# A change to a kernel

A Trainium2 kernel in raw Bass. Each change is traced through the code before it is run; then its result is given, and at the end why.

## The inputs

From the reference program:

~~~python
D_MODEL = 1024
BATCH = 1
SEQ = 1024
DEPTH = 1
DEC_BATCH = 8
DEC_SEQ = 16
PAST_LEN = 1024
CHUNK = 64
D_MIX = D_MODEL
D_ATTN = D_MIX // 2
D_POOL = D_MIX - D_ATTN
HEAD_DIM = 64
N_Q_HEADS = D_ATTN // HEAD_DIM
N_KV_HEADS = 2
Q_PER_KV = N_Q_HEADS // N_KV_HEADS
D_KV = N_KV_HEADS * HEAD_DIM
WINDOW = 128
WIN_CHUNKS = WINDOW // CHUNK
ROPE_THETA = 10000.0
POOL_WINDOWS = (2, 4, 8, 16)
N_POOL_GROUPS = len(POOL_WINDOWS)
POOL_GROUP = D_POOL // N_POOL_GROUPS
POOL_HIST = max(POOL_WINDOWS) - 1
D_IN = D_ATTN + 2 * D_KV + D_ATTN + D_POOL + D_POOL
LN_EPS = 1e-5
DN_ALPHA = (2 * DEPTH) ** 0.25
DN_BETA = (8 * DEPTH) ** -0.25
NEG_INF = -1e30
kernel_name = "hybrid_swa_sink_pool_streaming_step"
_drawn_inputs = setup_inputs
def setup_inputs(seed: int = 0) -> dict:
    key = jax.random.key(seed)
    ks = jax.random.split(key, 16)
    f32 = jnp.float32
    rows = min(WINDOW, PAST_LEN)
    nrm = lambda k, s, sc: jax.random.normal(k, s, f32) * sc
    w_in = nrm(ks[7], (DEPTH, D_MODEL, D_IN), D_MODEL ** -0.5)
    v0 = D_ATTN + D_KV
    w_in = w_in.at[:, :, v0:v0 + D_KV].multiply(DN_BETA)
    return {
        "x_prompt": nrm(ks[0], (BATCH, SEQ, D_MODEL), 1.0),
        "x_sample": nrm(ks[1], (DEC_BATCH, DEC_SEQ, D_MODEL), 1.0),
        "cache_k": nrm(ks[2], (DEPTH, DEC_BATCH, rows, N_KV_HEADS, HEAD_DIM), 1.0),
        "cache_v": nrm(ks[3], (DEPTH, DEC_BATCH, rows, N_KV_HEADS, HEAD_DIM), DN_BETA),
        "state_pool": nrm(ks[4], (DEPTH, DEC_BATCH, POOL_HIST, D_POOL), 1.0),
        "c_prompt": nrm(ks[5], (BATCH, D_MODEL), 1.0),
        "c_sample": nrm(ks[6], (DEC_BATCH, D_MODEL), 1.0),
        "w_ada": nrm(ks[8], (DEPTH, D_MODEL, 3 * D_MODEL), 0.5 * D_MODEL ** -0.5),
        "b_ada": nrm(ks[9], (DEPTH, 3 * D_MODEL), 0.02),
        "w_in": w_in,
        "attn_sinks": nrm(ks[10], (DEPTH, N_Q_HEADS), 0.5),
        "w_pool": nrm(ks[11], (DEPTH, N_POOL_GROUPS, POOL_GROUP, POOL_GROUP), POOL_GROUP ** -0.5),
        "pool_scale": 1.0 + nrm(ks[12], (DEPTH, D_POOL), 0.1),
        "w_out": nrm(ks[13], (DEPTH, D_MIX, D_MODEL), DN_BETA * D_MIX ** -0.5),
        "ln_g": 1.0 + nrm(ks[14], (DEPTH, D_MODEL), 0.05),
        "ln_b": nrm(ks[15], (DEPTH, D_MODEL), 0.02),
    }
def setup_inputs(seed=0):
    import zlib
    import numpy as np
    out = dict(_drawn_inputs(seed))
    spreads = {}
    factors = {'state_pool': 5.01, 'attn_sinks': 8.0, 'pool_scale': 8.0, 'ln_b': 2.869}
    for name, (base, spread) in spreads.items():
        noise = np.random.default_rng([zlib.crc32(name.encode()), seed]).standard_normal(out[name].shape)
        drawn = base * np.exp(spread * noise) if base else spread * noise
        out[name] = __import__('jax').numpy.asarray(drawn.astype(out[name].dtype))
    for name, factor in factors.items():
        out[name] = (out[name] * factor).astype(out[name].dtype)
    return out
~~~

## The kernel

This version passes the check below. Parts that the changes do not touch are left out, as marked.

~~~python
import concourse.bass as bass
from concourse import mybir
import numpy as np
F32 = mybir.dt.float32
F32R = mybir.dt.float32r
ALU = mybir.AluOpType
ACT = mybir.ActivationFunctionType
AX = mybir.AxisListType
P = 128
D = 1024
SEQ = 1024
NSEQ = 8
LS = 16
TOK = SEQ + NSEQ * LS
KT = D // P
TILES = TOK // P
NCH = 3
CW = TOK // NCH
PW2 = SEQ - 2 * CW
HD = 64
QB = 64
NQ = 16
WIN = 128
# ... lines 24 to 27 left out
EPS = 1e-5
SCALE = HD ** -0.5
# ... lines 30 to 36 stand in the diff
GROUPS = [3, 2, 1, 0]
U_BLK = [10 + 2 * GROUPS.index(g) for g in range(4)]
# ... lines 39 to 45 stand in the diff
        units += [("k", 0, c), ("v", 0, c)]
    units += [("ga", j, c) for j in range(4) for c in range(NCH)]
# ... lines 48 to 62 left out
UNITS = unit_list()
NU = len(UNITS)
BLOCK_OF = {"k": [K_BLK], "v": [V_BLK], "ga": GA_BLK, "q": Q_BLK, "u": U_BLK, "gp": GP_BLK}
def block_of(n):
    kind, j, _ = UNITS[n]
    return BLOCK_OF[kind][j] if kind in BLOCK_OF else None
LAST_UNIT = {block_of(n): n for n in range(NU) if block_of(n) is not None}
FIRST_UNIT = {block_of(n): n for n in reversed(range(NU)) if block_of(n) is not None}
LAST_PROJ = max(LAST_UNIT.values())
FREED_BY_ACT = ("v", "u", "r")
def freed_count(n):
    act = UNITS[n][0] in FREED_BY_ACT
    return act, sum((UNITS[m][0] in FREED_BY_ACT) == act for m in range(n + 1))
def count(kinds, n):
    return sum(UNITS[m][0] in kinds for m in range(n + 1))
def unit_index(kind, j, c):
    return UNITS.index((kind, j, c))
# ... lines 80 to 90 stand in the diff
    nk = min(i + 1, 3) * QB
    return min(nk, WIN), max(nk - WIN, 0)
# ... lines 93 to 95 left out
NEW = WIN - QB
OUTPUTS = [(t, 512 * half, 512) for t in range(TILES) for half in range(2)]
OUTPUTS[-1:] = [(TILES - 1, 512, 256), (TILES - 1, 768, 256)]
# ... lines 99 to 105 stand in the diff
                histT, ln_g, ln_b, ident_d, sel_d, ebc_d, brow_d, cos_d, sin_d,
                y_out, kT_out, vT_out, upT_out, usT_out, kcT_out, vc_out):
    top = [nc.sbuf_base + 31 & ~31]
    def place(name, shape, dt=F32, at=None):
        size = 4
        for s in shape[1:]:
            size *= s
        if at is None:
            at = top[0]
            top[0] = (at + size + 31) & ~31
        return nc.alloc_sbuf_tensor_at(name, shape, dt, offset=at)
    def region(size):
        at = top[0]
        top[0] = (at + size + 31) & ~31
        return at
    r_h = region(2 * KT * TOK * 4)
    h_hi = place("h_hi", [P, KT, TOK], F32R, at=r_h)
    h_lo = place("h_lo", [P, KT, TOK], F32R, at=r_h + KT * TOK * 4)
# ... lines 124 to 141 stand in the diff
    vT = place("vT", [P, TOK], at=r_p)
# ... lines 143 to 149 stand in the diff
    rt2 = place("rt2", [P, 2, CW], at=r_u + 2 * CW * 4)
    cosT = place("cosT", [P, TOK], at=r_u + 4 * CW * 4)
# ... lines 152 to 157 left out
    w_raw = place("w_raw", [P, RAW, KT, P])
# ... lines 159 to 168 left out
    w_hi = place("w_hi", [P, 2, KT, P], F32R, at=r_hl)
    w_lo = place("w_lo", [P, 2, KT, P], F32R, at=r_hl + 2 * KT * P * 4)
    m_hi = place("m_hi", [P, 2, KT, P], F32R, at=r_hl)
    m_lo = place("m_lo", [P, 2, KT, P], F32R, at=r_hl + 2 * KT * P * 4)
    part = place("part", [P, 2, 512])
# ... lines 174 to 176 left out
    ident = place("ident", [P, P])
# ... lines 178 to 181 left out
    cpad = place("cpad", [P, KT, 32])
    bT = place("bT", [P, 24])
    shT = place("shT", [P, KT, 9])
    s1T = place("s1T", [P, KT, 9])
# ... lines 186 to 195 left out
    rstd = place("rstd", [P, 2 * TILES])
    nmr = place("nmr", [P, 2 * TILES])
# ... lines 198 to 207 left out
    proj_ps = nc.alloc_psum_tensor("proj_ps", [P, 3, 512], F32)
    s_ps = nc.alloc_psum_tensor("s_ps", [P, 2, 512], F32)
    t_ps = nc.alloc_psum_tensor("t_ps", [P, 2, 512], F32)
    o_ps = nc.alloc_psum_tensor("o_ps", [P, 512], F32)
    sem = nc.alloc_semaphore
# ... lines 213 to 219 stand in the diff
    ld_hist = sem("ld_hist"); ld_ln = sem("ld_ln")
    ld_xf = [sem(f"ld_xf{i}") for i in range(2)]
    st_y = [sem(f"st_y{i}") for i in range(2)]
# ... lines 223 to 235 stand in the diff
        return slice(CW * c, CW * (c + 1))
# ... lines 237 to 243 stand in the diff
        def _(sp):
            sp.dma_start(cT[:], cT_d).then_inc(ld_c, 16)
# ... lines 246 to 265 stand in the diff
            def load_kv(p):
                pair = slice(2 * p, 2 * p + 2)
                sp.dma_start(Ks[:, p], kcT[pair].rearrange("s p t -> p s t")).then_inc(ld_kv[p], 16)
                sp.dma_start(Vs[:, p], vc[pair].rearrange("s p d -> p s d")).then_inc(ld_kv[p], 16)
# ... lines 270 to 278 left out
            def store_u(s):
                g = GROUPS[s]
# ... lines 281 to 318 stand in the diff
            load_w(6)
            load_w(7)
            load_w(8)
            sp.wait_ge(rope_done, NCH)
            sp.dma_start(kT_out, kT[:, SEQ - WIN:TOK]).then_inc(st_k, 16)
            sp.wait_ge(act_free, NCH)
            sp.dma_start(vT_out, vT[:, SEQ - WIN:TOK]).then_inc(st_v, 16)
# ... lines 326 to 352 left out
            sp.wait_ge(unit_done, LAST_PROJ + 1)
            sp.dma_start(lnG[:], ln_g.to_broadcast([P, D])).then_inc(ld_ln, 16)
# ... lines 355 to 361 stand in the diff
                sp.dma_start(xf[:, t % 2, :], x_all[t]).then_inc(ld_xf[t % 2], 16)
# ... lines 363 to 365 left out
            last = TILES - 1
# ... lines 367 to 377 left out
        def _(pe):
            def ada(a, slices=range(KT)):
                if a < 4:
                    w = wada[a]
                else:
                    w = wada_late
# ... lines 384 to 398 stand in the diff
                pe.wait_ge(ada_evac, a + 1)
                if a:
                    pe.wait_ge(mod_done, a)
# ... lines 402 to 428 stand in the diff
                    dd = sB if j % 2 == 0 else sA
                    mm = pe.matmul(bank[:, 0:CW], wp[:, j, :], dd[:, cols(c)], start=True, stop=True)
                elif kind == "r":
                    pe.wait_ge(ld_brow, 16)
                    mm = pe.matmul(bank[:], ebc[:, j, :], part[:, c, :], start=True, stop=True)
# ... lines 434 to 462 stand in the diff
                    if m < 4:
                        c = 4 * m + i
                        w = P if c < NQ - 1 else QB
                        mm = pe.transpose(t_ps[0:w, m % 2, P * i:P * (i + 1)], vT[:, QB * c:QB * c + w], ident[:])
                    else:
                        t0 = SEQ + LS * (4 * (m - 4) + i)
                        mm = pe.transpose(t_ps[0:NEW + LS, m % 2, P * i:P * (i + 1)], vT[:, t0 - NEW:t0 + LS], ident[:])
# ... lines 470 to 570 left out
            def output(ms, k):
                for m in ms:
# ... lines 573 to 576 left out
                    pe.matmul(o, m_hi[:, t % 2, k, :], wo_lo[:, k, w], start=False, stop=False)
# ... lines 578 to 612 stand in the diff
                for i in SLOTS.get(n, []):
                    slot(i)
            pe.wait_ge(mhi_done, 1)
            pe.wait_ge(mlo_v, 1)
            wait_bank(NU)
            wait_bank(NU + 1)
# ... lines 619 to 624 left out
            for m in range(2, len(OUTPUTS)):
# ... lines 626 to 631 left out
                else:
                    pe.wait_ge(g_done, m - 2)
# ... lines 634 to 637 left out
        @block.scalar
# ... lines 639 to 660 stand in the diff
                    act.wait_ge(unit_done, LAST_UNIT[b - 2] + 1)
                act.activation(w_hi[:, b % 2], w_raw[:, b % RAW], ACT.Copy).then_inc(whi_done, 1)
            def evac_unit(n):
                kind, j, c = UNITS[n]
# ... lines 665 to 719 left out
            def mixed_high(t):
                act.wait_ge(mix_done, 2 * t + 2 if t < TILES - 1 else NSTEP)
                act.wait_ge(dve_free, freed_count(unit_index("z", GROUPS[3], t // 3))[1])
                if t >= 2:
                    act.wait_ge(y_done, 2 * (t - 1))
                act.activation(m_hi[:, t % 2], mixed[:, :, P * t:P * (t + 1)], ACT.Copy).then_inc(mhi_done, 1)
# ... lines 726 to 761 stand in the diff
            after = {7: 4, 11: 5}
            for n in range(6, NU):
# ... lines 764 to 787 left out
        def _(dve):
            steps = [0]
            def link(ins):
                steps[0] += 1
                ins.then_inc(dve_step, 1)
                dve.wait_ge(dve_step, steps[0])
            def stats(t, src):
                b = t % 2
                dve.bn_stats(bnst[:, b, 0:6], src[:, 0:512])
                link(dve.bn_stats(bnst[:, b, 6:12], src[:, 512:1024]))
                mean_var(t)
            def mean_var(t, pieces=2):
                b = t % 2
                link(dve.bn_aggr(mv[:, b, :], bnst[:, b, 0:6 * pieces]))
# ... lines 802 to 850 stand in the diff
                if kind in ("v", "u", "r"):
                    return
                if kind in ("k", "q"):
# ... lines 854 to 870 left out
                    last = dve.tensor_tensor(qP[:, nq * c:nq * c + pw // QB, j, :], a, b, ALU.add)
                    if c == 2:
                        a, b = (x[:, r, pw:CW].rearrange("p (s t) -> p s t", t=LS) for x in (rt1, rt2))
                        last = dve.tensor_tensor(qS[:, :, j, :], a, b, ALU.add)
                    last.then_inc(rope_done, 1)
                elif kind in ("ga", "gp"):
# ... lines 877 to 884 stand in the diff
                    dve.wait_ge(unit_done, n + 1)
                    dve.wait_ge(dve_free, freed_count(unit_index("gp", j, c))[1])
                    dst = mixed[:, 4 + j, cols(c)]
                    dve.scalar_tensor_tensor(dst, src, psc2[:, j:j + 1], dst, ALU.mult, ALU.mult).then_inc(dve_free, 1)
# ... lines 889 to 964 left out
            dve.memset(mhalf[:], -0.5).then_inc(consts_v, 1)
            dve.wait_ge(thc_done, 1)
            dve.scalar_tensor_tensor(cpad[:, :, 0:9], thc[:], 1.0, cT[:], ALU.add, ALU.mult).then_inc(c_done, 1)
            for m in range(HIST):
                last = dve.memset(invc[:, m:m + 1], 1.0 / (m + 1))
            link(last)
# ... lines 971 to 1009 stand in the diff
                if n == 9:
# ... lines 1011 to 1014 left out
                kind, j, c = UNITS[n]
# ... lines 1016 to 1029 left out
            for m, (t, w0, n) in enumerate(OUTPUTS):
                row = 0 if t < TILES - 1 else 1
                w = slice(w0, w0 + n)
                r = yr[:, t % 2, w]
                dve.wait_ge(y_done, m + 1)
# ... lines 1035 to 1041 stand in the diff
                dve.wait_ge(g_done, m + 1)
                dve.wait_ge(ld_xf[t % 2], 16 * (t // 2 + 1))
                dve.scalar_tensor_tensor(r, xf[:, t % 2, w], ALPHA, r, ALU.mult, ALU.add).then_inc(r_done, 1)
                dve.wait_ge(r_done, m + 1)
                size = 512 if t < TILES - 1 else 256
                for c in range(w0 // size, (w0 + n) // size):
                    last = dve.bn_stats(bnst[:, (TILES + t) % 2, 6 * c:6 * c + 6], yr[:, t % 2, size * c:size * (c + 1)])
# ... lines 1049 to 1062 left out
        def _(pool):
            steps = [0]
            def link(ins):
                steps[0] += 1
                ins.then_inc(pool_step, 1)
                pool.wait_ge(pool_step, steps[0])
            def inv_std(t):
                pool.wait_ge(stats_done, t + 1)
                power = pool.tensor_tensor(rstd[:, t:t + 1], veps[:, t:t + 1], mhalf[:], ALU.pow)
                if t < TILES:
                    link(power)
                    power = pool.tensor_tensor(nmr[:, t:t + 1], nmu[:, t:t + 1], rstd[:, t:t + 1], ALU.mult)
                power.then_inc(rstd_done, 1)
# ... lines 1076 to 1086 stand in the diff
                    pool.wait_ge(rope_done, 15)
                    link(pool.memset(uext[:, 0:HIST], 0.0))
                pool.wait_ge(act_free, freed_count(unit_index("u", g, 1 + part))[1])
# ... lines 1090 to 1094 left out
                for m in range(g + 1):
# ... lines 1096 to 1098 left out
                    ins = pool.tensor_tensor(dst[:, a:b], src[:, a:b], src[:, a - lag:b - lag], ALU.add)
# ... lines 1100 to 1103 left out
                    ins.then_inc(sum_done, 1)
            pool.wait_ge(consts_v, 1)
# ... lines 1106 to 1122 stand in the diff
                w_low(b)
# ... lines 1124 to 1138 left out
def projection_columns():
    perm = head_dims()
    pair = [np.r_[HD * j:HD * (j + 1), HD * (4 + j):HD * (5 + j)] for j in range(4)]
    qpair = [np.r_[HD * j + perm, HD * (4 + j) + perm] for j in range(4)]
    k = 512 + np.r_[perm, HD + perm]
    v = 640 + np.arange(P)
# ... lines 1145 to 1150 stand in the diff
    inv = (10000.0 ** (-np.arange(half) / half)).astype(np.float32)
    ang = (inv[:, None] * pos[None, :]).astype(np.float64)
# ... lines 1153 to 1156 left out
    ident = np.eye(P, dtype=np.float32)
# ... lines 1158 to 1167 left out
def kernel(x_prompt, x_sample, cache_k, cache_v, state_pool, c_prompt, c_sample, w_ada, b_ada, w_in, attn_sinks, w_pool,
# ... lines 1169 to 1171 left out
    A = np.asarray
    cos, sin, ident, sel, ebc = tables()
# ... lines 1174 to 1178 left out
    pair = np.concatenate([np.r_[HD * j:HD * (j + 1), HD * (4 + j):HD * (5 + j)] for j in range(4)])
    arrays = {
# ... lines 1181 to 1187 stand in the diff
        "pscale_d": A(pool_scale)[0].reshape(4, P).T,
        "sinkp_d": np.repeat(sinks.reshape(4, 2).T, QB, axis=0),
        "sinks_d": np.tile(np.repeat(sinks.reshape(2, 4).T, LS, axis=0), (2, 1)),
# ... lines 1191 to 1221 left out
~~~

## The check

Each version is built for the chip and then run in the instruction-level simulator with its race detector on. The run must end, and the outputs must be finite and agree with the reference within bounds. A version can fail by a data race, a semaphore race, a deadlock, NaN or inf, wrong values, a read of memory that it has not written, or a refusal by the build. The simulator fills memory that was never written with NaN and refuses most reads of bytes that still belong to an earlier tile.

## Change 1, to the kernel above

~~~diff
--- before.py
+++ after.py
@@ -30,7 +30,6 @@
 UE = HIST + SEQ
 UW = UE + NSEQ * (HIST + LS)
 UB = (UW + 7) // 8 * 8
-ADA = [0, 2, 1, 3, 4, 5]
 K_BLK, V_BLK = 0, 1
 GA_BLK = [2, 3, 4, 5]
 Q_BLK = [6, 7, 8, 9]
@@ -39,7 +38,7 @@
 GP_BLK = [11 + 2 * GROUPS.index(g) for g in range(4)]
 NBLK = 18
 RAW = 4
-XS = 6
+HX = 5
 def unit_list():
     units = []
     for c in range(NCH):
@@ -80,11 +79,15 @@
 GATES = [n for n in range(NU) if UNITS[n][0] in ("ga", "gp")]
 PLACES = [n for n in range(28, LAST_PROJ) if block_of(n) is not None] + [NU - 1] + [NU + m for m in range(1, 2 * TILES)]
 SLOTS = {PLACES[4 * s // 3]: [s] for s in range(NSTEP + 2)}
-H_ORDER = [(c, g) for pair in ((0, 1), (2, 3)) for c in range(2) for g in pair] + [(2, g) for g in range(4)]
-POOL_LOW = [(0, 0), (0, 2), (1, 2), (2, 0), (2, 2)]
-EARLY = 3
-def low_count(c, g):
-    return sum((x in POOL_LOW) == ((c, g) in POOL_LOW) for x in H_ORDER[:H_ORDER.index((c, g)) + 1])
+T_ORDER = [("p", c, k) for c in range(2) for k in range(4)] + [("p", c, k) for a in (4, 6) for c in range(2) for k in (a, a + 1)]
+T_ORDER += [("s", 2, 0)] + [("p", 2, k) for k in range(4)] + [("s", 2, 1)] + [("p", 2, k) for k in range(4, KT)]
+HI_ORDER = T_ORDER[:16] + [T_ORDER[m] for m in (17, 16, 18, 19, 20, 22, 21, 23, 24, 25)]
+LOW_ORDER = [x for x in T_ORDER if x[0] == "p"]
+SPARE_UNIT = 2
+BANK_BEFORE = {5: 3, 6: 0}
+DVE_LOW = 3
+def hi_count(x):
+    return HI_ORDER.index(x) + 1
 def keys_of(i):
     if i >= NQ:
         return WIN, LS
@@ -99,7 +102,7 @@
 POOL_WO = (3, 4)
 def wo_low_count(k):
     same = sum((x in POOL_WO) == (k in POOL_WO) for x in range(k + 1))
-    return NBLK + same if k in POOL_WO else same
+    return NBLK - DVE_LOW + same if k in POOL_WO else same
 def seconds(i):
     return sum(keys_of(s)[1] > 0 for s in range(i + 1))
 def hybrid_step(nc, x_all, cT_d, bT_d, w_ada, w_in, w_out, w_pool, pscale_d, sinkp_d, sinks_d, kcT, vc, kc_tail, vc_tail,
@@ -124,18 +127,18 @@
     wo_hi = place("wo_hi", [P, KT, D], F32R, at=r_h)
     wo_lo = place("wo_lo", [P, KT, D], F32R, at=r_h + KT * TOK * 4)
     r_mx = region(KT * TOK * 4)
-    xnT = place("xnT", [P, KT, TOK], at=r_mx)
+    xs = place("xs", [P, TILES, D], at=r_mx)
     mixed = place("mixed", [P, KT, TOK], at=r_mx)
     r_q = region(4 * TOK * 4)
     qP = place("qP", [P, NQ, 4, QB], at=r_q)
     qS = place("qS", [P, NSEQ, 4, LS], at=r_q + NQ * 4 * QB * 4)
-    xs = place("xs", [P, XS, D], at=r_q)
     wada_late = place("wada_late", [P, KT, 512], at=r_q)
     wada = [place(f"wada{i}", [P, KT, 512], at=r_h + o * TOK * 4) for i, o in enumerate((0, KT, KT // 2, KT + KT // 2))]
-    r_a = top[0]
+    r_v = top[0]
     Vc = place("Vc", [P, NQ, P])
+    hx = place("hx", [P, HX, CW], at=r_v)
+    assert HX * CW <= (NQ - 1) * P
     r_p = top[0]
-    assert r_q + XS * D * 4 <= r_p
     Pb = place("Pb", [P, 2, 4, 192])
     PT1 = place("PT1", [P, 512])
     PT2 = place("PT2", [P, 512])
@@ -143,7 +146,9 @@
     r_k = top[0]
     kT = place("kT", [P, TOK])
     th = place("th", [P, 2, CW])
+    r_ks = top[0]
     Ks = place("Ks", [P, NSP, 2, WIN])
+    hs = place("hs", [P, 2, KT // 2, P], at=r_ks)
     Vs = place("Vs", [P, NSP, 2, P])
     r_u = region(3 * UB * 4)
     rt1 = place("rt1", [P, 2, CW], at=r_u)
@@ -213,7 +218,7 @@
     ld_c = sem("ld_c"); ld_id = sem("ld_id"); ld_small = sem("ld_small"); ld_cs = sem("ld_cs"); ld_brow = sem("ld_brow")
     ld_ada = [[sem(f"ld_ada{i}_{h}") for h in range(2)] for i in range(4)]
     ld_late = sem("ld_late")
-    ld_x = [sem(f"ld_x{i}") for i in range(XS)]
+    ld_x = [sem(f"ld_x{i}") for i in range(TILES)]
     ld_w = [sem(f"ld_w{i}") for i in range(RAW)]
     ld_wo = [sem(f"ld_wo{k}") for k in range(KT)]
     ld_kv = [sem(f"ld_kv{i}") for i in range(NSP)]
@@ -223,13 +228,13 @@
     st_u = sem("st_u"); st_misc = sem("st_misc"); st_k = sem("st_k"); st_v = sem("st_v")
     ada_done = sem("ada_done"); sel_done = sem("sel_done"); xt_done = sem("xt_done"); unit_done = sem("unit_done")
     vt_done = sem("vt_done"); s_done = sem("s_done"); t_done = sem("t_done"); pv_done = sem("pv_done"); y_done = sem("y_done")
-    thc_done = sem("thc_done"); xn_done = sem("xn_done"); ada_evac = sem("ada_evac"); xte_hi = sem("xte_hi")
+    thc_done = sem("thc_done"); xn_done = sem("xn_done"); ada_evac = sem("ada_evac"); hs_done = sem("hs_done")
     hhi_done = sem("hhi_done"); whi_done = sem("whi_done"); act_free = sem("act_free"); th_done = sem("th_done")
     exp_done = sem("exp_done"); es_done = sem("es_done"); pt1_done = sem("pt1_done"); mhi_done = sem("mhi_done")
-    dve_step = sem("dve_step"); c_done = sem("c_done"); stats_done = sem("stats_done"); xte_lo = sem("xte_lo"); mod_done = sem("mod_done")
+    dve_step = sem("dve_step"); c_done = sem("c_done"); stats_done = sem("stats_done"); mod_done = sem("mod_done")
     hx_done = sem("hx_done"); hlo_v = sem("hlo_v"); dve_free = sem("dve_free"); rope_done = sem("rope_done")
     d_done = sem("d_done"); max_done = sem("max_done"); p_done = sem("p_done"); pt2_done = sem("pt2_done"); mix_done = sem("mix_done")
-    vte_done = sem("vte_done"); mlo_v = sem("mlo_v"); mlo_p = sem("mlo_p"); r_done = sem("r_done"); g_done = sem("g_done"); wlo_v = sem("wlo_v"); consts_v = sem("consts_v")
+    vte_done = sem("vte_done"); mlo_v = sem("mlo_v"); mlo_p = sem("mlo_p"); r_done = sem("r_done"); g_done = sem("g_done"); wlo_v = sem("wlo_v"); wlo_e = sem("wlo_e"); consts_v = sem("consts_v")
     pool_step = sem("pool_step"); rstd_done = sem("rstd_done"); wlo_done = sem("wlo_done"); hlo_p = sem("hlo_p"); sum_done = sem("sum_done")
     yb_done = sem("yb_done")
     def cols(c):
@@ -237,7 +242,12 @@
     def w_out_raw(k):
         return wo_raw[:, (NBLK + k) % RAW, :] if k < RAW else wo_rest[:, k - RAW, :]
     def unit_bank(n):
-        return s_ps[:, 0, :] if n == EARLY else proj_ps[:, n % 3, :]
+        return s_ps[:, 0, :] if n == SPARE_UNIT else proj_ps[:, 2 if n == SPARE_UNIT + 1 else n % 3, :]
+    def w_low_done(eng, b):
+        if b < DVE_LOW:
+            eng.wait_ge(wlo_e, b + 1)
+        else:
+            eng.wait_ge(wlo_done, b - DVE_LOW + 1)
     block = nc.Block()
     with block as block:
         @block.sync
@@ -246,20 +256,18 @@
             def load_ada(a):
                 for h in range(2):
                     k = slice(KT // 2 * h, KT // 2 * (h + 1))
-                    sp.dma_start(wada[a][:, k, :], w_ada[ADA[a]][:, k, :]).then_inc(ld_ada[a][h], 16)
+                    sp.dma_start(wada[a][:, k, :], w_ada[a][:, k, :]).then_inc(ld_ada[a][h], 16)
             def load_x(t):
-                if t >= XS:
-                    sp.wait_ge(xt_done, 2 * (t - XS + 1))
-                sp.dma_start(xs[:, t % XS, :], x_all[t]).then_inc(ld_x[t % XS], 16)
+                sp.dma_start(xs[:, t, :], x_all[t]).then_inc(ld_x[t], 16)
             def load_w(b):
                 if b >= RAW:
                     sp.wait_ge(whi_done, b - RAW + 1)
-                    sp.wait_ge(wlo_done, b - RAW + 1)
+                    w_low_done(sp, b - RAW)
                 sp.dma_start(w_raw[:, b % RAW], w_in[b]).then_inc(ld_w[b % RAW], 16)
             def load_w_out(k):
                 if k < RAW:
                     sp.wait_ge(whi_done, NBLK + k - RAW + 1)
-                    sp.wait_ge(wlo_done, NBLK + k - RAW + 1)
+                    w_low_done(sp, NBLK + k - RAW)
                 elif k == RAW:
                     sp.wait_ge(s_done, NQ)
                 sp.dma_start(w_out_raw(k), w_out[k]).then_inc(ld_wo[k], 16)
@@ -281,38 +289,37 @@
                 sp.wait_ge(act_free, freed_count(unit_index("u", g, NCH - 1))[1])
                 sp.dma_start(upT_out[g], uext[:, UE - HIST:UE]).then_inc(st_u, 16)
                 sp.dma_start(usT_out[g], samples_u()[:, :, LS:HIST + LS]).then_inc(st_u, 16)
-            load_ada(0)
             load_x(0)
+            load_x(1)
+            load_x(2)
             sp.dma_start(ident[:], ident_d).then_inc(ld_id, 16)
             sp.dma_start(sel[:], sel_d).then_inc(ld_id, 16)
             sp.dma_start(bT[:], bT_d).then_inc(ld_id, 16)
-            load_x(1)
-            load_x(2)
-            load_ada(1)
+            load_ada(0)
             load_w(0)
             load_w(1)
+            load_ada(1)
             load_x(3)
             load_x(4)
             load_x(5)
+            load_ada(2)
+            load_ada(3)
             load_x(6)
             load_x(7)
             load_x(8)
-            load_ada(2)
-            load_ada(3)
+            load_w(2)
             sp.dma_start(cosT[:], cos_d).then_inc(ld_cs, 16)
             sp.dma_start(sinT[:], sin_d).then_inc(ld_cs, 16)
-            load_w(2)
+            load_w(3)
             sp.dma_start(ebc[:], ebc_d).then_inc(ld_small, 16)
             sp.dma_start(wp[:], w_pool).then_inc(ld_small, 16)
             sp.dma_start(psc[:], pscale_d).then_inc(ld_small, 16)
             sp.dma_start(skp[:], sinkp_d).then_inc(ld_small, 16)
             sp.dma_start(sks[:], sinks_d).then_inc(ld_small, 16)
-            load_w(3)
-            sp.wait_ge(xt_done, 2 * TILES)
-            sp.dma_start(wada_late[:], w_ada[ADA[4]]).then_inc(ld_late, 16)
+            sp.dma_start(wada_late[:], w_ada[4]).then_inc(ld_late, 16)
             load_w(4)
             sp.wait_ge(ada_done, 5)
-            sp.dma_start(wada_late[:], w_ada[ADA[5]]).then_inc(ld_late, 16)
+            sp.dma_start(wada_late[:], w_ada[5]).then_inc(ld_late, 16)
             load_w(5)
             sp.wait_ge(ada_evac, 6)
             sp.dma_start(part[9:10, :, :], brow_d).then_inc(ld_brow, 16)
@@ -355,7 +362,7 @@
             sp.dma_start(lnB[:], ln_b.to_broadcast([P, D])).then_inc(ld_ln, 16)
             sp.wait_ge(whi_done, NBLK + KT)
             sp.wait_ge(wlo_v, KT - len(POOL_WO))
-            sp.wait_ge(wlo_done, NBLK + len(POOL_WO))
+            w_low_done(sp, NBLK + len(POOL_WO) - 1)
             for t in range(TILES):
                 if t >= 2:
                     sp.wait_ge(r_done, 2 * (t - 1))
@@ -384,15 +391,18 @@
                     pe.wait_ge(ld_late, 16 * (a - 3))
                 if a == 0:
                     pe.wait_ge(c_done, 1)
-                if a >= 2:
-                    pe.wait_ge(ada_evac, a - 1)
-                if a == 4:
-                    pe.wait_ge(act_free, freed_count(EARLY)[1])
+                if 1 <= a < 4:
+                    pe.wait_ge(ada_evac, a)
+                elif a == 4:
+                    pe.wait_ge(dve_free, freed_count(SPARE_UNIT)[1])
+                elif a == 5:
+                    pe.wait_ge(ada_evac, 4)
+                b = a % 2 if a >= 4 else 1
                 for k in slices:
                     if a < 4 and k % (KT // 2) == 0:
                         pe.wait_ge(ld_ada[a][k // (KT // 2)], 16)
                     g = 32 * (k % 4)
-                    mm = pe.matmul(s_ps[g:g + 32, a % 2, :], cpad[:, k, :], w[:, k, :], start=(k < 4), stop=(k >= 4), tile_position=(0, g))
+                    mm = pe.matmul(s_ps[g:g + 32, b, :], cpad[:, k, :], w[:, k, :], start=(k < 4), stop=(k >= 4), tile_position=(0, g))
                 if slices[-1] == KT - 1:
                     mm.then_inc(ada_done, 1)
             def select(a):
@@ -402,27 +412,60 @@
                 for m in range(4):
                     mm = pe.matmul(o_ps[:, 9 * m:9 * m + 9], part[:, a % 2, P * m:P * (m + 1)], sel[:], start=True, stop=True)
                 mm.then_inc(sel_done, 1)
-            def x_transpose(t):
-                pe.wait_ge(xn_done, t + 1)
-                if t == 0:
-                    pe.wait_ge(ld_id, 48)
-                for h in range(2):
-                    if t:
-                        pe.wait_ge(xte_hi if h else xte_lo, t)
-                    for k in range(4):
-                        mm = pe.transpose(t_ps[:, h, P * k:P * (k + 1)], xs[:, t % XS, P * (4 * h + k):P * (4 * h + k + 1)], ident[:])
+            def x_transpose(*taus):
+                for tau in taus:
+                    kind, c, k = T_ORDER[tau]
+                    b = tau % 2
+                    if tau == 0:
+                        pe.wait_ge(ld_id, 48)
+                    if tau >= 2:
+                        pe.wait_ge(hx_done, tau - 1)
+                    if kind == "s":
+                        pe.wait_ge(xn_done, TILES)
+                        for i in range(4):
+                            m = 4 * k + i
+                            mm = pe.transpose(t_ps[:, b, P * i:P * (i + 1)], xs[:, TILES - 1, P * m:P * (m + 1)], ident[:])
+                    else:
+                        for t in range(3 * c, min(3 * c + 3, TILES - 1)):
+                            pe.wait_ge(xn_done, t + 1)
+                            i = t - 3 * c
+                            mm = pe.transpose(t_ps[:, b, P * i:P * (i + 1)], xs[:, t, P * k:P * (k + 1)], ident[:])
                     mm.then_inc(xt_done, 1)
             def wait_bank(n):
-                if n == EARLY:
-                    pe.wait_ge(ada_evac, 3)
-                elif n >= 3:
-                    act, v = freed_count(n - 3 if n != EARLY + 3 else 0)
+                if n >= 4:
+                    act, v = freed_count(BANK_BEFORE.get(n, n - 3))
                     pe.wait_ge(act_free if act else dve_free, v)
-            def unit(n, slices=range(KT)):
+            def weights_ready(b):
+                pe.wait_ge(whi_done, b + 1)
+                w_low_done(pe, b)
+            def first_unit(n, slices, taus=()):
                 kind, j, c = UNITS[n]
                 bank = unit_bank(n)
+                b = block_of(n)
+                w = b % 2
+                taus = list(taus)
                 if slices[0] == 0:
                     wait_bank(n)
+                    weights_ready(b)
+                for k in slices:
+                    if c == 2 and k % 4 == 0:
+                        pe.wait_ge(hhi_done, hi_count(("s", 2, k // 4)))
+                    pe.wait_ge(hhi_done, hi_count(("p", c, k)))
+                    pe.matmul(bank[:, 0:CW], w_hi[:, w, k, :], h_hi[:, k, cols(c)], start=(k == 0), stop=False)
+                    pe.matmul(bank[:, 0:CW], w_lo[:, w, k, :], h_hi[:, k, cols(c)], start=False, stop=False)
+                    if taus:
+                        x_transpose(taus.pop(0))
+                for k in slices:
+                    pe.wait_ge(hlo_p, LOW_ORDER.index(("p", c, k)) + 1)
+                    if c == 2:
+                        pe.wait_ge(hlo_v, k // 4 + 1)
+                    mm = pe.matmul(bank[:, 0:CW], w_hi[:, w, k, :], h_lo[:, k, cols(c)], start=False, stop=(k == KT - 1))
+                if slices[-1] == KT - 1:
+                    mm.then_inc(unit_done, 1)
+            def unit(n):
+                kind, j, c = UNITS[n]
+                bank = unit_bank(n)
+                wait_bank(n)
                 if kind == "z":
                     pe.wait_ge(d_done, GROUPS.index(j) + 1)
                     pe.wait_ge(ld_small, 80)
@@ -434,29 +477,20 @@
                 else:
                     b = block_of(n)
                     w = b % 2
-                    if n == FIRST_UNIT[b] and slices[0] == 0:
-                        pe.wait_ge(whi_done, b + 1)
-                        pe.wait_ge(wlo_done, b + 1)
-                    if kind == "k":
-                        for k in slices:
-                            if k % 2 == 0:
-                                pe.wait_ge(hhi_done, H_ORDER.index((c, k // 2)) + 1)
-                            pe.matmul(bank[:, 0:CW], w_hi[:, w, k, :], h_hi[:, k, cols(c)], start=(k == 0), stop=False)
-                            pe.matmul(bank[:, 0:CW], w_lo[:, w, k, :], h_hi[:, k, cols(c)], start=False, stop=False)
-                        for k in slices:
-                            if k % 2 == 0:
-                                pe.wait_ge(hlo_p if (c, k // 2) in POOL_LOW else hlo_v, low_count(c, k // 2))
-                            mm = pe.matmul(bank[:, 0:CW], w_hi[:, w, k, :], h_lo[:, k, cols(c)], start=False, stop=(k == KT - 1))
-                    else:
-                        for k in slices:
-                            hi, lo = h_hi[:, k, cols(c)], h_lo[:, k, cols(c)]
-                            pe.matmul(bank[:, 0:CW], w_hi[:, w, k, :], hi, start=(k == 0), stop=False)
-                            pe.matmul(bank[:, 0:CW], w_hi[:, w, k, :], lo, start=False, stop=False)
-                            mm = pe.matmul(bank[:, 0:CW], w_lo[:, w, k, :], hi, start=False, stop=(k == KT - 1))
-                if slices[-1] == KT - 1:
-                    mm.then_inc(unit_done, 1)
+                    if n == FIRST_UNIT[b]:
+                        weights_ready(b)
+                    for k in range(KT):
+                        hi, lo = h_hi[:, k, cols(c)], h_lo[:, k, cols(c)]
+                        pe.matmul(bank[:, 0:CW], w_hi[:, w, k, :], hi, start=(k == 0), stop=False)
+                        pe.matmul(bank[:, 0:CW], w_hi[:, w, k, :], lo, start=False, stop=False)
+                        mm = pe.matmul(bank[:, 0:CW], w_lo[:, w, k, :], hi, start=False, stop=(k == KT - 1))
+                mm.then_inc(unit_done, 1)
             def v_transposes(m):
-                pe.wait_ge(vte_done, m - 1) if m >= 2 else pe.wait_ge(xte_hi if m else xte_lo, TILES)
+                if m >= 2:
+                    pe.wait_ge(vte_done, m - 1)
+                else:
+                    pe.wait_ge(hx_done, len(T_ORDER))
+                    pe.wait_ge(hhi_done, len(HI_ORDER))
                 if m == 0:
                     pe.wait_ge(act_free, NCH)
                 for i in range(4):
@@ -578,35 +612,37 @@
                     mm = pe.matmul(o, m_lo[:, t % 2, k, :], wo_hi[:, k, w], start=False, stop=(k == KT - 1))
                     if k == KT - 1:
                         mm.then_inc(y_done, 1)
-            low, high = range(KT // 2), range(KT // 2, KT)
+            x_transpose(0, 1)
             ada(0)
-            x_transpose(0)
-            x_transpose(1)
-            ada(1, low)
-            x_transpose(2)
-            ada(1, high)
             select(0)
+            first_unit(0, (0, 1), (2, 3))
+            first_unit(1, (0, 1))
+            ada(1)
             select(1)
-            unit(0, low)
-            x_transpose(3)
-            unit(1, low)
-            x_transpose(4)
-            x_transpose(5)
+            first_unit(0, (2, 3))
+            first_unit(1, (2, 3))
             ada(2)
-            x_transpose(6)
+            x_transpose(4, 5)
             select(2)
-            ada(3, low)
-            unit(2, low)
-            ada(3, high)
-            x_transpose(7)
+            first_unit(2, (0, 1, 2, 3), (6, 7))
+            ada(3)
+            first_unit(3, (0, 1), (8, 9))
             select(3)
-            x_transpose(8)
-            unit(3, low)
-            for n in range(4):
-                unit(n, high)
+            first_unit(3, (2, 3))
+            first_unit(0, (4, 5), (10,))
+            first_unit(1, (4, 5), (11,))
+            first_unit(2, (4, 5), (12,))
+            first_unit(3, (4, 5), (13,))
+            first_unit(0, (6, 7), (14,))
+            first_unit(1, (6, 7), (15,))
+            first_unit(2, (6, 7), (16,))
+            first_unit(3, (6, 7), (17,))
+            x_transpose(18)
+            first_unit(4, range(KT), range(19, len(T_ORDER)))
+            first_unit(5, range(KT))
             after = {6: [(v_transposes, 0), (v_transposes, 1)], 7: [(ada, 4), (v_transposes, 2), (v_transposes, 3)],
                      8: [(v_transposes, 4), (v_transposes, 5)], 11: [(ada, 5)]}
-            for n in range(4, NU):
+            for n in range(6, NU):
                 unit(n)
                 for f, a in after.get(n, []):
                     f(a)
@@ -639,22 +675,25 @@
         def _(act):
             def normalise(t):
                 act.wait_ge(rstd_done, t + 1)
-                act.activation(xs[:, t % XS, :], xs[:, t % XS, :], ACT.Identity, bias=nmr[:, t:t + 1], scale=rstd[:, t:t + 1]).then_inc(xn_done, 1)
+                act.activation(xs[:, t, :], xs[:, t, :], ACT.Identity, bias=nmr[:, t:t + 1], scale=rstd[:, t:t + 1]).then_inc(xn_done, 1)
             def evac_ada(a):
                 act.wait_ge(ada_done, a + 1)
                 if a >= 2:
                     act.wait_ge(sel_done, min(a - 1, 4))
-                act.activation(part[:, a % 2, :], s_ps[:, a % 2, :], ACT.Identity, scale=0.5).then_inc(ada_evac, 1)
-            def evac_xt(t):
-                if 3 <= t < 6:
-                    act.wait_ge(xt_done, 2 * t + 1)
-                    act.activation(xnT[:, 0:4, P * t:P * (t + 1)], t_ps[:, 0, :].rearrange("p (k t) -> p k t", t=P), ACT.Copy).then_inc(xte_lo, 1)
-                act.wait_ge(xt_done, 2 * t + 2)
-                act.activation(xnT[:, 4:8, P * t:P * (t + 1)], t_ps[:, 1, :].rearrange("p (k t) -> p k t", t=P), ACT.Copy).then_inc(xte_hi, 1)
-            def h_high(c, groups=range(4)):
-                for g in groups:
-                    act.wait_ge(hx_done, H_ORDER.index((c, g)) + 1)
-                    act.activation(h_hi[:, 2 * g:2 * g + 2, cols(c)], xnT[:, 2 * g:2 * g + 2, cols(c)], ACT.Copy).then_inc(hhi_done, 1)
+                b = a % 2 if a >= 4 else 1
+                act.activation(part[:, a % 2, :], s_ps[:, b, :], ACT.Identity, scale=0.5).then_inc(ada_evac, 1)
+            def h_high(*which):
+                for m in which:
+                    kind, c, k = HI_ORDER[m]
+                    tau = T_ORDER.index(HI_ORDER[m])
+                    if kind == "s":
+                        act.wait_ge(hs_done, k + 1)
+                        act.activation(h_hi[:, 4 * k:4 * k + 4, SEQ:TOK], hs[:, k], ACT.Copy).then_inc(hhi_done, 1)
+                    else:
+                        pw = CW if c < 2 else PW2
+                        act.wait_ge(hx_done, tau + 1)
+                        i = LOW_ORDER.index(HI_ORDER[m])
+                        act.activation(h_hi[:, k, CW * c:CW * c + pw], hx[:, i % HX, 0:pw], ACT.Copy).then_inc(hhi_done, 1)
             def w_high(b):
                 act.wait_ge(ld_w[b % RAW], 16 * (b // RAW + 1))
                 if b >= 2:
@@ -726,36 +765,30 @@
             act.wait_ge(ld_c, 16)
             act.activation(thc[:], cT[:], ACT.Tanh, scale=0.5).then_inc(thc_done, 1)
             normalise(0)
+            normalise(1)
+            normalise(2)
             evac_ada(0)
-            normalise(1)
-            evac_xt(0)
-            normalise(2)
-            evac_xt(1)
-            evac_xt(2)
             w_high(0)
+            h_high(0, 1)
             w_high(1)
             evac_ada(1)
-            h_high(0, (0, 1))
+            h_high(2, 3)
             normalise(3)
             normalise(4)
-            evac_xt(3)
             normalise(5)
-            evac_xt(4)
+            evac_ada(2)
+            h_high(4, 5, 6, 7)
+            evac_ada(3)
             normalise(6)
-            evac_xt(5)
-            evac_ada(2)
+            h_high(8, 9)
             normalise(7)
-            h_high(1, (0, 1))
-            evac_xt(6)
+            h_high(10)
             normalise(8)
-            evac_ada(3)
-            evac_xt(7)
-            evac_xt(8)
-            h_high(0, (2, 3))
-            h_high(1, (2, 3))
+            h_high(11, 12, 13, 14, 15)
             evac_unit(1)
-            h_high(2)
+            h_high(*range(16, 21))
             evac_unit(3)
+            h_high(*range(21, len(HI_ORDER)))
             w_high(2)
             evac_unit(5)
             w_high(3)
@@ -802,49 +835,46 @@
                 dve.tensor_scalar(nmu[:, t:t + 1], mv[:, b, 0:1], -1.0, None, ALU.mult)
                 dve.tensor_scalar(veps[:, t:t + 1], mv[:, b, 1:2], EPS, None, ALU.add).then_inc(stats_done, 1)
             def x_stats(t):
-                dve.wait_ge(ld_x[t % XS], 16 * (t // XS + 1))
-                stats(t, xs[:, t % XS, :])
+                dve.wait_ge(ld_x[t], 16)
+                stats(t, xs[:, t, :])
             def w_low(b):
                 dve.wait_ge(whi_done, b + 1)
-                dve.tensor_tensor(w_lo[:, b % 2], w_raw[:, b % RAW], w_hi[:, b % 2].bitcast(F32), ALU.subtract).then_inc(wlo_done, 1)
-            def evac_xt(t):
-                dve.wait_ge(xt_done, 2 * t + 1)
-                dve.tensor_copy(xnT[:, 0:4, P * t:P * (t + 1)], t_ps[:, 0, :].rearrange("p (k t) -> p k t", t=P)).then_inc(xte_lo, 1)
+                dve.tensor_tensor(w_lo[:, b % 2], w_raw[:, b % RAW], w_hi[:, b % 2].bitcast(F32), ALU.subtract).then_inc(wlo_e, 1)
             def modulation(a):
                 dve.wait_ge(sel_done, a + 1)
                 if a == 0:
                     dve.wait_ge(ld_id, 48)
-                ci = ADA[a]
-                dst = shT if ci < 2 else s1T
-                k0 = 4 * (ci % 2)
-                dve.scalar_tensor_tensor(dst[:, k0:k0 + 4, :], o_ps[:, 0:36].rearrange("p (k s) -> p k s", s=9), 0.0 if ci < 2 else 1.0,
-                                         bT[:, 4 * ci:4 * ci + 4].unsqueeze(2).to_broadcast([P, 4, 9]), ALU.add, ALU.add).then_inc(mod_done, 1)
-            def h_ops(c, groups=range(4)):
-                dve.wait_ge(mod_done, groups[-1] + 1)
-                tiles = 3 * c + 3 if c < 2 else TILES - 1
-                dve.wait_ge(xte_hi, tiles)
-                dve.wait_ge(xte_lo, tiles)
-                pw = CW if c < 2 else PW2
-                for g in groups:
-                    for k in (2 * g, 2 * g + 1):
-                        x = xnT[:, k, CW * c:CW * c + pw]
-                        last = dve.tensor_scalar(x, x, s1T[:, k, 0:1], shT[:, k, 0:1], ALU.mult, ALU.add)
-                    if c < 2:
-                        last.then_inc(hx_done, 1)
-                if c == 2:
-                    link(last)
-            def h_samples(half):
-                dve.wait_ge(xte_hi, TILES)
-                dve.wait_ge(xte_lo, TILES)
-                ks = slice(KT // 2 * half, KT // 2 * (half + 1))
-                v = xnT[:, ks, SEQ:TOK].rearrange("p k (s t) -> p k s t", t=LS)
-                link(dve.tensor_tensor(v, v, s1T[:, ks, 1:9].unsqueeze(3).to_broadcast([P, KT // 2, NSEQ, LS]), ALU.mult))
-                dve.tensor_tensor(v, v, shT[:, ks, 1:9].unsqueeze(3).to_broadcast([P, KT // 2, NSEQ, LS]), ALU.add).then_inc(hx_done, 2)
-            def h_low(c, groups):
-                for g in groups:
-                    dve.wait_ge(hhi_done, H_ORDER.index((c, g)) + 1)
-                    w = slice(2 * g, 2 * g + 2)
-                    dve.tensor_tensor(h_lo[:, w, cols(c)], xnT[:, w, cols(c)], h_hi[:, w, cols(c)].bitcast(F32), ALU.subtract).then_inc(hlo_v, 1)
+                ks = slice(2 * a, 2 * a + 2)
+                sums = o_ps[:, 0:36].rearrange("p (k s) -> p k s", s=9)
+                for m, (dst, one) in enumerate(((shT, 0.0), (s1T, 1.0))):
+                    bias = bT[:, KT * m + 2 * a:KT * m + 2 * a + 2].unsqueeze(2).to_broadcast([P, 2, 9])
+                    last = dve.scalar_tensor_tensor(dst[:, ks, :], sums[:, 2 * m:2 * m + 2, :], one, bias, ALU.add, ALU.add)
+                last.then_inc(mod_done, 1)
+            def h_full(*taus):
+                for tau in taus:
+                    kind, c, k = T_ORDER[tau]
+                    b = tau % 2
+                    if kind == "s":
+                        ks = slice(4 * k, 4 * k + 4)
+                        dve.wait_ge(mod_done, 2 * k + 2)
+                        dve.wait_ge(xt_done, tau + 1)
+                        v = hs[:, k].rearrange("p k (s t) -> p k s t", t=LS)
+                        x = t_ps[:, b, :].rearrange("p (k s t) -> p k s t", k=4, t=LS)
+                        dve.tensor_tensor(v, x, s1T[:, ks, 1:9].unsqueeze(3).to_broadcast([P, 4, NSEQ, LS]), ALU.mult).then_inc(hx_done, 1)
+                        dve.wait_ge(hx_done, tau + 1)
+                        dve.tensor_tensor(v, v, shT[:, ks, 1:9].unsqueeze(3).to_broadcast([P, 4, NSEQ, LS]), ALU.add).then_inc(hs_done, 1)
+                        continue
+                    i = LOW_ORDER.index(T_ORDER[tau])
+                    pw = CW if c < 2 else PW2
+                    if i >= HX:
+                        dve.wait_ge(hlo_p, i - HX + 1)
+                    dve.wait_ge(mod_done, k // 2 + 1)
+                    dve.wait_ge(xt_done, tau + 1)
+                    dve.tensor_scalar(hx[:, i % HX, 0:pw], t_ps[:, b, 0:pw], s1T[:, k, 0:1], shT[:, k, 0:1], ALU.mult, ALU.add).then_inc(hx_done, 1)
+            def samples_low(half):
+                dve.wait_ge(hhi_done, hi_count(("s", 2, half)))
+                ks = slice(4 * half, 4 * half + 4)
+                dve.tensor_tensor(h_lo[:, ks, SEQ:TOK], hs[:, half], h_hi[:, ks, SEQ:TOK].bitcast(F32), ALU.subtract).then_inc(hlo_v, 1)
             def evac_unit(n):
                 kind, j, c = UNITS[n]
                 src = unit_bank(n)[:, 0:CW]
@@ -877,8 +907,7 @@
                     i = count(("ga", "gp"), n) - 1
                     dve.wait_ge(th_done, i + 1)
                     if n == FIRST_UNIT[GA_BLK[0]]:
-                        dve.wait_ge(hlo_p, len(POOL_LOW))
-                        dve.wait_ge(hhi_done, 12)
+                        dve.wait_ge(xt_done, len(T_ORDER))
                     dst = mixed[:, j if kind == "ga" else 4 + j, cols(c)]
                     dve.scalar_tensor_tensor(dst, th[:, i % 2, :], 1.0, src, ALU.add, ALU.mult).then_inc(dve_free, 1)
                 else:
@@ -971,39 +1000,32 @@
             x_stats(0)
             x_stats(1)
             x_stats(2)
-            evac_xt(0)
-            evac_xt(1)
-            evac_xt(2)
+            modulation(0)
             w_low(0)
-            modulation(0)
+            h_full(0, 1)
             w_low(1)
+            x_stats(3)
             modulation(1)
-            h_ops(0, (0, 1))
-            x_stats(3)
-            h_low(0, (1,))
+            h_full(2, 3)
             x_stats(4)
             x_stats(5)
+            h_full(4)
+            modulation(2)
+            h_full(5, 6, 7)
             x_stats(6)
+            h_full(8)
             x_stats(7)
+            h_full(9)
+            modulation(3)
             x_stats(8)
-            h_ops(1, (0, 1))
-            modulation(2)
-            h_low(1, (0, 1))
-            evac_xt(6)
-            evac_xt(7)
-            modulation(3)
-            h_ops(0, (2, 3))
-            evac_xt(8)
-            h_ops(1, (2, 3))
-            h_low(0, (3,))
-            h_ops(2, (0, 1))
-            h_low(1, (3,))
-            h_samples(0)
-            h_ops(2, (2, 3))
-            h_samples(1)
+            h_full(*range(10, 19))
+            samples_low(0)
+            h_full(19, 20, 21, 22, 23)
+            samples_low(1)
+            h_full(24, 25)
             evac_unit(0)
-            h_low(2, (1, 3))
             evac_unit(2)
+            w_low(2)
             evac_unit(4)
             after = {6: [0, 1], 7: [2, 3], 8: [4, 5]}
             for n in range(6, NU):
@@ -1035,7 +1057,7 @@
                 if m == 0:
                     dve.wait_ge(act_free, freed_count(unit_index("r", 1, 1))[1])
                     dve.wait_ge(whi_done, NBLK + KT)
-                    dve.wait_ge(wlo_done, NBLK + len(POOL_WO))
+                    w_low_done(dve, NBLK + len(POOL_WO) - 1)
                 if t >= 2 and w0 == 0:
                     dve.wait_ge(st_y[t % 2], 16 * (t // 2))
                 dve.tensor_tensor(r, proj_ps[:, (NU + m) % 3, 0:n], gateB[:, row, w], ALU.mult).then_inc(g_done, 1)
@@ -1076,11 +1098,15 @@
             def w_low(b):
                 pool.wait_ge(whi_done, b + 1)
                 pool.tensor_tensor(w_lo[:, b % 2], w_raw[:, b % RAW], w_hi[:, b % 2].bitcast(F32), ALU.subtract).then_inc(wlo_done, 1)
-            def h_low(c, groups):
-                for g in groups:
-                    pool.wait_ge(hhi_done, H_ORDER.index((c, g)) + 1)
-                    w = slice(2 * g, 2 * g + 2)
-                    pool.tensor_tensor(h_lo[:, w, cols(c)], xnT[:, w, cols(c)], h_hi[:, w, cols(c)].bitcast(F32), ALU.subtract).then_inc(hlo_p, 1)
+            def h_low(*which):
+                for i in which:
+                    x = LOW_ORDER[i]
+                    _, c, k = x
+                    pw = CW if c < 2 else PW2
+                    w = slice(CW * c, CW * c + pw)
+                    pool.wait_ge(hx_done, T_ORDER.index(x) + 1)
+                    pool.wait_ge(hhi_done, hi_count(x))
+                    pool.tensor_tensor(h_lo[:, k, w], hx[:, i % HX, 0:pw], h_hi[:, k, w].bitcast(F32), ALU.subtract).then_inc(hlo_p, 1)
             def window_sums(s, part):
                 g = GROUPS[s]
                 if s == 0 and part == 0:
@@ -1106,17 +1132,19 @@
             inv_std(0)
             inv_std(1)
             inv_std(2)
-            h_low(0, (0,))
+            h_low(0, 1)
             inv_std(3)
+            h_low(2, 3)
             inv_std(4)
             inv_std(5)
+            h_low(4, 5, 6, 7)
             inv_std(6)
+            h_low(8)
             inv_std(7)
+            h_low(9)
             inv_std(8)
-            h_low(0, (2,))
-            h_low(1, (2,))
-            h_low(2, (0, 2))
-            for b in range(2, NBLK):
+            h_low(*range(10, len(LOW_ORDER)))
+            for b in range(DVE_LOW, NBLK):
                 s = (b - 12) // 2 if b < NBLK - 1 else 3
                 if b >= 12 and (b % 2 == 0):
                     window_sums(s, 0)
@@ -1145,6 +1173,8 @@
     ga = [768 + p for p in pair]
     pooled = [a for g in GROUPS for a in (1280 + P * g + np.arange(P), 1792 + P * g + np.arange(P))]
     return np.concatenate([k, v, *ga, *qpair, *pooled])
+def modulation_columns():
+    return np.concatenate([np.r_[256 * a:256 * (a + 1), D + 256 * a:D + 256 * (a + 1)] for a in range(4)] + [np.arange(2 * D, 3 * D)])
 def tables():
     pos = np.concatenate([np.arange(SEQ), np.tile(1024 + np.arange(LS), NSEQ)]).astype(np.float32)
     half = HD // 2
@@ -1181,7 +1211,7 @@
         "x_all": np.concatenate([A(x_prompt)[0], A(x_sample).reshape(-1, D)], 0).reshape(TILES, P, D),
         "cT_d": c_all.T.reshape(KT, P, 9).transpose(1, 0, 2),
         "bT_d": A(b_ada)[0].reshape(24, P).T,
-        "w_ada": A(w_ada)[0].reshape(KT, P, 6, 512).transpose(2, 1, 0, 3),
+        "w_ada": A(w_ada)[0][:, modulation_columns()].reshape(KT, P, 6, 512).transpose(2, 1, 0, 3),
         "w_in": A(w_in)[0][:, projection_columns()].reshape(KT, P, NBLK, P).transpose(2, 1, 0, 3),
         "w_out": A(w_out)[0][np.r_[pair, 512:1024]].reshape(KT, P, D),
         "w_pool": A(w_pool)[0].transpose(1, 0, 2),
~~~

### Trace

1. The diff in order.
 - Constants: `ADA` goes, `XS` becomes `HX = 5`; `T_ORDER`, `HI_ORDER`, `LOW_ORDER`, `SPARE_UNIT`, `BANK_BEFORE`, `DVE_LOW` arrive.
 - SBUF: `xs` takes nine tiles at `r_mx`; `hx` lies over `Vc`, `hs` over `Ks`; `wada_late` stays at `r_q`.
 - Semaphores: `xte_hi`/`xte_lo` go; `hs_done`, `wlo_e` arrive; `ld_x` has one per tile.
 - SP: new load order; the wait on `xt_done` before `wada_late` goes.
 - PE: transposes per (chunk, k), `first_unit` in slices, `ada` on `s_ps` bank 1 for a<4.
 - ACT, DVE, Pool: matching orders. Host: `modulation_columns`.

2. Orders. The first eight of `T_ORDER` are (c0,k0..3),(c1,k0..3). Taus 8–11 are (0,4),(0,5),(1,4),(1,5); 12–15 are (0,6),(0,7),(1,6),(1,7). Tau 16 is s0, 17–20 are p2 k0..3, 21 is s1, 22–25 are p2 k4..7: 26 in all. `HI_ORDER` is T[0..15], then 17,16,18,19,20,22,21,23,24,25: also 26. `LOW_ORDER` has 24, with p2 k0..3 at 16–19 and k4..7 at 20–23.

3. Space: is `xs` within `mixed`? 9·1024·4 = 36864 bytes per partition; `mixed` has 8·1152·4 = 36864. Equal. `hx` is 5·384·4 = 7680; `Vc` is 16·128·4 = 8192, and the assert 1920 ≤ 1920 holds. `hs` is 2·4·128·4 = 4096; `Ks` is NSP·2·128·4, and NSP ≥ 4 for eight samples in pairs. It fits.

4. Are `wada` buffers under `h_hi`/`h_lo` overwritten while ada reads them? Row offsets in units of TOK·4 = 4608 bytes: wada0 at 0, wada1 at KT=8 rows (h_lo start), wada2 at 4 (h_hi k=4), wada3 at 12 (h_lo k=4). Each is 8·512·4 = 16384 bytes, 3.56 rows: k0–3 or k4–7. h_hi k0–3 must follow ada(0): `h_high(0)` waits `hx_done` 1, whose op waits `mod_done` 1, after `select(0)` after ada 0. h_lo k0–3 (wada1) must follow ada(1): `hlo` from Pool `h_low(0)` waits only `hx_done` 1 and `hhi_done` 1. What holds it behind ada(1)?

5. PE order: `ada(0)`, `select(0)`, `first_unit(0,(0,1),(2,3))`, `first_unit(1,(0,1))`, `ada(1)`. The first `first_unit` has a second loop: `pe.wait_ge(hlo_p, LOW_ORDER.index(("p", c, k)) + 1)` for k=0,1. So PE waits for h_lo k0 and k1 before it reaches `ada(1)`, which reads `wada[1]` at `r_h + KT*TOK*4`, the very bytes of h_lo k0. If unit 0 is the k unit of chunk 0 as before, h_lo is written before ada(1) reads its weights. The offset in `place(f"wada{i}", ..., at=r_h + o * TOK * 4)` for o=(0, KT, KT//2, KT+KT//2): wada1 is o=KT=8, and 8·1152·4 = 36864 = `KT * TOK * 4`, the offset of `h_lo`. That appears a certain clobber, so the unseen offsets deserve a check: is h_lo at r_h + KT·TOK·4? `h_lo = place("h_lo", ..., at=r_h + KT * TOK * 4)`: yes.

6. Does the wada1 DMA at least come first? SP issues `load_ada(1)` after `load_w(1)` with no wait on any engine. h_lo k0 for columns 0–383 spans bytes 0–1535 of wada1, i.e. wada[1][:,0,0:384]. Pool `h_low(0)` writes `h_lo[:, 0, 0:384]` after `hhi_done` 1; nothing waits on `ld_ada[1]`. PE later runs `ada(1)` with `pe.wait_ge(ada_evac, 1)` and `ld_ada[1][h]`, reading 4 KiB-row k=0 columns over h_lo values.

7. Is there a reading in which the two do not meet? `unit_list` starts `for c in range(NCH): units += [("k", 0, c), ("v", 0, c)]`, so UNITS[0] = ("k",0,0), UNITS[1] = ("v",0,0), UNITS[2] = ("k",0,1), UNITS[3] = ("v",0,1). `first_unit(0,...)` thus has c=0, waiting `hlo_p` 1 and 2 for ("p",0,0) and ("p",0,1). 

 Pool's chain up to `h_low(0, 1)` is `inv_std(0..2)`, then `hx_done` 1 and `hhi_done` 1; DVE's is `modulation(0)`, `w_low(0)`, `h_full(0, 1)`; ACT's is `evac_ada(0)`, `w_high(0)`, `h_high(0, 1)`. None needs `ada_done` 2 or `ld_ada[1]`. The write to `h_lo` therefore comes before `ada(1)` on every schedule, because PE itself waits for it. In the old text `h_ops(0, (0, 1))` had `mod_done` 2, so `ada(1)` had been read first; that wait is now `k // 2 + 1` = 1 for k0 and k1.

8. How does it show? The `load_ada(1)` DMA writes rows 0–3.56 of `h_lo` with its completion on `ld_ada[1]`, and Pool writes `h_lo[:, 0, 0:384]` and `h_lo[:, 1, 0:384]` (bytes 0–1535 and 4608–6143) without any wait on that semaphore. The DMA is issued after `load_w(1)`, and completion on a queue gives no order by the Trainium skill's DMA page: only the full completion count does. Two unordered writes to the same bytes stand, plus PE's read of `h_lo` as moving operand in `first_unit(0, (0, 1), ...)` against the same DMA. If the DMA lands first, `ada(1)` multiplies by low parts instead of `w_ada` values and the modulation for k2, k3 is wrong; if it lands later, the low part holds weights.

9. The other two overlays. wada2 covers h_hi k4–7, first written by `h_high(8)`, behind `mod_done` 3, hence after `ada(2)`. wada3 covers h_lo k4–7, first written by `h_low(8)` after `hx_done` 9, whose transpose tau 8 stands on PE behind `ada(3)`. Both close. Only wada1 is exposed.

10. PSUM. `ada(0..3)` all use `s_ps` bank 1, each later one behind `ada_evac` a. Unit 2 is in `s_ps` bank 0, unit 3 in `proj_ps` bank 2, unit 4 in bank 1 after unit 1, unit 5 in bank 2 after unit 3, unit 6 in bank 0 after unit 0. Four open groups hold four banks: proj 0, proj 1, s 0, proj 2. `ada(4)` on s bank 0 waits on `freed_count(2)` of `dve_free`; unit 2 is k, freed by DVE. Closed.

11. Transposes: tau≥2 waits `hx_done` tau−1, which frees bank tau%2 from tau−2. For an "s" tau, `hx_done` follows the multiply, which is the PSUM read. Closed. `hx` slots: i≥5 waits `hlo_p` i−4, and Pool waits `hhi_done` before that subtract, so ACT has read the slot too.

12. Deadlock check at the deepest point: PE's `first_unit(0,(0,1),(2,3))` issues tau 2 after `hx_done` 1 and tau 3 after 2; both come from `h_full(0,1)`. Tau 4 waits `hx_done` 3, with `h_full(2,3)` behind `modulation(1)`, after `select(1)`. No cycle. `w_low_done` splits blocks 0–2 on `wlo_e` and later ones at b−2 on `wlo_done`; Pool's range starts at 3, so counts agree.

13. `wada_late` at `r_q` no longer shares with `xs`; its first load needs no wait. `modulation_columns` gives 256 shift then 256 scale columns per a, and `sums[:, 2*m:2*m+2]` with bias `KT*m + 2*a` matches.

14. Weighing: the rest of the change closes, but `wada[1]` lies over `h_lo` k0–3 and Pool's first low parts are written without order against its load. That overlap is met on any schedule, before the wrong modulation could reach an output. The forecast is a data race, with wrong values as the second possibility.

Verdict before the run: it fails with a data race (chance of passing: 6 in 100).

### Result

The version read memory that it had not written, or went out of bounds.

~~~text
RuntimeError: Attempt to read data for sbuf tensor wada1_59 (id: 16) accessed memory that's potentially conflicting with
  - h_lo_50 (line 119, 
~~~

## Trying a fix

Steps 5 to 7 found it: the cut message's `wada1_59` is `wada[1]`, read by `ada(1)`, and `h_lo_50` is the conflicting tensor. A repair needs bytes untouched before `ada(1)`; `r_q`, vacated by `xs`, fits and keeps the early units.

~~~diff
--- before.py
+++ after.py
@@ -134,5 +134,5 @@
     qS = place("qS", [P, NSEQ, 4, LS], at=r_q + NQ * 4 * QB * 4)
     wada_late = place("wada_late", [P, KT, 512], at=r_q)
-    wada = [place(f"wada{i}", [P, KT, 512], at=r_h + o * TOK * 4) for i, o in enumerate((0, KT, KT // 2, KT + KT // 2))]
+    wada = [place(f"wada{i}", [P, KT, 512], at=o) for i, o in enumerate((r_h, r_q, r_h + KT // 2 * TOK * 4, r_h + (KT + KT // 2) * TOK * 4))]
     r_v = top[0]
     Vc = place("Vc", [P, NQ, P])
@@ -317,4 +317,5 @@
             sp.dma_start(skp[:], sinkp_d).then_inc(ld_small, 16)
             sp.dma_start(sks[:], sinks_d).then_inc(ld_small, 16)
+            sp.wait_ge(ada_done, 2)
             sp.dma_start(wada_late[:], w_ada[4]).then_inc(ld_late, 16)
             load_w(4)
~~~

At `r_q`, `wada[1]` takes 16384 of 18432 bytes and no longer meets `h_lo`. Its new neighbour in time is `wada_late`, whose first load now waits for `ada_done` 2, after both halves landed and were read. Everything `ada(1)` needs is issued earlier by SP, so no cycle arises. The other three overlays are written after their reads. What remains is a fault in the many new orders or in lines left out; a pass is more likely. Chance of passing: 77 in 100.

The patched version passed the check.

The run confirms that the refused read is gone and the patched orders complete with right values; no chip ran the patched version. The patch cures the fault: `wada[1]` no longer shares bytes with `h_lo`, so the load's race with Pool's write goes too. The early units stay. It gives up a first `wada_late` load free of `ada(1)`: the added wait holds it, and SP's later loads, until `ada_done` 2.

## Why change 1 failed

The deciding rule is the check's own: most reads of bytes that another tile holds are refused, that of `ada(1)` among them. Before the change, `h_ops(0, (0, 1))` waited for `mod_done` 2, so `ada(1)` had read its weights before any `h_lo` was written; the change lowered that to `k // 2 + 1`, which is 1 for k0 and k1. It also put `ada(1)` on PE behind `first_unit(0, (0, 1), (2, 3))`, which waits for those two low parts, so Pool's write always comes before the read.

A chip would be harmed, by the code alone (not run): if the load lands before Pool's write, `ada(1)` multiplies low parts as weights; if after, it overwrites low parts.

The trace in hindsight. Steps 4 to 7 found the overlap and the certain order; the forecast failed at steps 8 and 14. Step 14 says the overlap "is met on any schedule" yet ranks "a data race" first. The unordered pair, the `load_ada(1)` DMA against Pool's write, is real in the code but was not the reported failure. Step 7 had already shown that Pool's write is ordered before PE's read, so those two do not race: where the load lands before Pool's write, `ada(1)` reads bytes that `h_lo` now holds. The check's text, "refuses most reads of bytes that still belong to an earlier tile", points to that outcome, and neither step applied it.

Step 6's "4 KiB-row" is wrong: one k row of `wada[1]` is 512·4 = 2048 bytes.

Step 13's "its first load needs no wait" held only while `wada_late` had `r_q` to itself in that phase; in the patched version `wada[1]` lies there first, and the wait is needed.

To carry over. When a change starts consuming part of a result earlier, check every buffer laid under that result for a reader that no wait puts before the writes of that part. If a wait proves that the overwrite comes before the read, those two do not race, but the read can be refused; the load that fills the buffer needs an order against the overwrite as well.
